# A change to a kernel

A Trainium2 kernel in raw Bass. Each change is traced through the code before it is run; then its result is given, and at the end why.

## The inputs

From the reference program:

~~~python
D_MODEL = 1024
BATCH = 1
SEQ = 256
DEPTH = 2
D_A = 512
CONV_WIDTH = 3
H_B = 4
DK_B = 128
DV_B = 128
D_BK = H_B * DK_B
D_BV = H_B * DV_B
HGRN_CHUNK = 16
G_C = 4
GC_CH = 128
D_C = G_C * GC_CH
SGU_CHUNK = 128
D_FF = 2816
N_EXPERTS = 8
TOP_K = 2
D_FF_EXPERT = 2816
N_DENSE = (DEPTH + 1) // 2
N_MOE = DEPTH // 2
N_IN = 3 * D_A + 2 * D_BK + 2 * D_BV + 2 * D_C + 3 * D_MODEL
EPS = 1e-6
LB_FLOOR = 1e-30
kernel_name = "hybrid_conv_hgrn2_gmlp_moe_adaln"
_drawn_inputs = setup_inputs
def setup_inputs(seed: int = 0) -> dict:
    key = jax.random.key(seed)
    ks = jax.random.split(key, 32)
    f32 = jnp.float32
    def nrm(k, shape, scale):
        return jax.random.normal(k, shape, f32) * scale
    return {
        "x": nrm(ks[0], (BATCH, SEQ, D_MODEL), 1.0),
        "c": nrm(ks[1], (BATCH, D_MODEL), 1.0),
        "ada_w": nrm(ks[2], (DEPTH, D_MODEL, 6 * D_MODEL), D_MODEL ** -0.5),
        "ada_b": nrm(ks[3], (DEPTH, 6 * D_MODEL), 0.02),
        "norm_mix_w": 1.0 + nrm(ks[4], (DEPTH, D_MODEL), 0.02),
        "norm_ffn_w": 1.0 + nrm(ks[5], (DEPTH, D_MODEL), 0.02),
        "w_in": nrm(ks[6], (DEPTH, D_MODEL, N_IN), D_MODEL ** -0.5),
        "conv_w": nrm(ks[7], (DEPTH, CONV_WIDTH, D_A), CONV_WIDTH ** -0.5),
        "hgrn_lb_logits": nrm(ks[8], (DEPTH, D_BK), 0.5),
        "hgrn_norm_w": 1.0 + nrm(ks[9], (DEPTH, D_BV), 0.02),
        "sgu_norm_w": 1.0 + nrm(ks[10], (DEPTH, D_C), 0.02),
        "sgu_w": nrm(ks[11], (DEPTH, G_C, SGU_CHUNK, SGU_CHUNK), SGU_CHUNK ** -0.5),
        "sgu_b": 1.0 + nrm(ks[12], (DEPTH, G_C, SGU_CHUNK), 0.1),
        "w_br_a": nrm(ks[13], (DEPTH, D_A, D_MODEL), D_A ** -0.5),
        "w_br_b": nrm(ks[14], (DEPTH, D_BV, D_MODEL), D_BV ** -0.5),
        "w_br_c": nrm(ks[15], (DEPTH, D_C, D_MODEL), D_C ** -0.5),
        "w_o": nrm(ks[16], (DEPTH, D_MODEL, D_MODEL), D_MODEL ** -0.5),
        "ffn_w1": nrm(ks[17], (N_DENSE, D_MODEL, D_FF), D_MODEL ** -0.5),
        "ffn_w3": nrm(ks[18], (N_DENSE, D_MODEL, D_FF), D_MODEL ** -0.5),
        "ffn_w2": nrm(ks[19], (N_DENSE, D_FF, D_MODEL), D_FF ** -0.5),
        "moe_router_w": nrm(ks[20], (N_MOE, D_MODEL, N_EXPERTS), D_MODEL ** -0.5),
        "moe_router_b": nrm(ks[21], (N_MOE, N_EXPERTS), 0.01),
        "moe_w1": nrm(ks[22], (N_MOE, N_EXPERTS, D_MODEL, D_FF_EXPERT), D_MODEL ** -0.5),
        "moe_w3": nrm(ks[23], (N_MOE, N_EXPERTS, D_MODEL, D_FF_EXPERT), D_MODEL ** -0.5),
        "moe_w2": nrm(ks[24], (N_MOE, N_EXPERTS, D_FF_EXPERT, D_MODEL), D_FF_EXPERT ** -0.5),
        "final_norm_w": 1.0 + nrm(ks[25], (D_MODEL,), 0.02),
    }
def setup_inputs(seed=0):
    import zlib
    import numpy as np
    out = dict(_drawn_inputs(seed))
    spreads = {}
    factors = {'hgrn_lb_logits': 3.821,
     'hgrn_norm_w': 14.009,
     'sgu_norm_w': 17.71,
     'moe_router_b': 33.455,
     'final_norm_w': 7.944,
     'norm_ffn_w': 3.29}
    for name, (base, spread) in spreads.items():
        noise = np.random.default_rng([zlib.crc32(name.encode()), seed]).standard_normal(out[name].shape)
        drawn = base * np.exp(spread * noise) if base else spread * noise
        out[name] = __import__('jax').numpy.asarray(drawn.astype(out[name].dtype))
    for name, factor in factors.items():
        out[name] = (out[name] * factor).astype(out[name].dtype)
    return out
~~~

## The kernel

This version passes the check below. Parts that the changes do not touch are left out, as marked.

~~~python
from contextlib import ExitStack
import concourse.bass as bass
from concourse import mybir
P = 128
F32 = mybir.dt.float32
F32R = mybir.dt.float32r
I32 = mybir.dt.int32
U32 = mybir.dt.uint32
U8 = mybir.dt.uint8
ALU = mybir.AluOpType
ACT = mybir.ActivationFunctionType
AX_X = mybir.AxisListType.X
T = 256
TT = T // P
D = 1024
KD = D // P
HB = 4
FF = 2816
NF = FF // P
NE = 8
DEPTH = 2
# ... lines 22 to 36 left out
BRANCHES = ["a", "c", "b"]
ADA_B, C_ROW, LB_ROW, NA_ROWS = 0, 96, 104, 112
NMIX, NFFN, CONV, HNW, SNW, NB_ROWS = 0, 16, 32, 56, 64, 72
PIECE = 1024
# ... lines 41 to 44 left out
RAW = 11
SPL = 6
AHEAD = SPL - 1
assert NPC % RAW == 0 and NPC % SPL == 0 and NPC % 3 == 0
# ... lines 49 to 60 stand in the diff
G_END = [sum(HID_PIECES[:g + 1]) for g in range(len(GROUPS))]
G_W1 = [G_END[g] - HID_PIECES[g] // 2 for g in range(len(GROUPS))]
GATHER_AT = HID + 8
LAST_TURN = 2
def unit_plan():
    plan = [(("x", j), "A") for j in range(4)] + [(("vec", 0), "A")]
# ... lines 67 to 81 left out
def event_plan():
    plan = []
    for l in range(DEPTH):
        plan += [((l, "norm1"), "A")]
        if l == 0:
# ... lines 87 to 94 stand in the diff
            plan += [("down0", "D"), ("down1", "D")]
    plan += [("gather0", "tokens")]
    return plan
UNITS = unit_plan()
EVENTS = event_plan()
UNIT_AT = {k: n for n, (k, _) in enumerate(UNITS)}
EVENT_AT = {k: n for n, (k, _) in enumerate(EVENTS)}
def unit_signals():
    used = direct = 0
    signal = {}
    for key, _ in UNITS:
        kind = key[1] if len(key) == 3 and isinstance(key, tuple) else key[0]
        if kind in ("i", "v", "ffn"):
            used += 4 if key[-1] % 2 == 0 else 0
            signal[key] = ("used", used, used)
        elif kind in HEAD_GROUPS or kind in ("gatea", "gateb", "gatec", "wo", "ya", "yb", "yc"):
            used += 1 if kind[0] == "y" else 2
# ... lines 112 to 118 stand in the diff
def dense_pieces():
    sections = iter(ADA_ORDER)
    out = []
    def section():
        s = next(sections)
        return [(("ada", k), "ada_w", s // 6, k * P, (s % 6) * D, PIECE) for k in range(KD)]
# ... lines 125 to 127 left out
    for k, piece in enumerate(zero):
        out.append(((("mod", 1 + DIRECT0.index(k)) if k in DIRECT0 else ("ada", k)),) + piece[1:])
    for l in range(DEPTH):
        for g in HEAD_GROUPS:
            if g in ("i", "v"):
# ... lines 133 to 146 stand in the diff
        out += [("split", "w_o", l, q * 512, 256 * j, 256) for j in range(4) for q in range(2)]
        if l == 0:
            ada = sum((section() for _ in FFN_ADA), [])
            for pair in range(NF // 2):
                out += [("split", w, 0, q * 512, 256 * pair, 256) for w in ("ffn_w1", "ffn_w3") for q in range(2)]
                out += ada[:FFN_TAKE[pair]]
                ada = ada[FFN_TAKE[pair]:]
# ... lines 154 to 160 stand in the diff
PIECES = dense_pieces()
RAW0 = len(PIECES)
SPLIT_POS = [pos for pos, p in enumerate(PIECES) if p[0] == "split"]
ADA_POS = [pos for pos, p in enumerate(PIECES) if p[0][0] in ("ada", "ada1")]
MOD_POS = [pos for pos, p in enumerate(PIECES) if p[0][0] == "mod"]
# ... lines 166 to 172 stand in the diff
def program(nc, x, c, ada_w, ada_b, norm_mix_w, norm_ffn_w, w_in, conv_w, lb_logits, hgrn_norm_w,
            sgu_norm_w, sgu_w, sgu_b, w_br_a, w_br_b, w_br_c, w_o, ffn_w1, ffn_w3, ffn_w2,
            router_w, router_b, moe_w1, moe_w3, moe_w2, final_norm_w, out):
    W_BR = {"a": w_br_a, "b": w_br_b, "c": w_br_c}
    with ExitStack() as ctx:
        def sb(name, shape, dt=F32):
            return ctx.enter_context(nc.sbuf_tensor(name, shape, dt))
        def sem(name):
            return ctx.enter_context(nc.semaphore(name))
# ... lines 182 to 185 left out
        raw = sb("raw", [P, RAW, PIECE])
        split = sb("split", [P, SPL, 2, PIECE], F32R)
        yS = sb("yS", [P, 2, HB, T], F32R)
        with ExitStack() as dense:
            hS = dense.enter_context(nc.sbuf_tensor("hS", [P, 2, KD, T], F32R))
            merged = dense.enter_context(nc.sbuf_tensor("merged", [P, KD, T], F32))
        hidE = sb("hidE", [P, 2, NF, CAP], F32R)
        xE = sb("xE", [P, 2, KD, CAP], F32R)
        sb("spare", [P, max(3 * KD * T - 2 * (NF + KD) * CAP, 0) + 2])
# ... lines 195 to 200 stand in the diff
        wT = sb("wT", [P, DEPTH, HB, P])
        sgub = sb("sgub", [P, DEPTH, HB, P])
        vecs = sb("vecs", [P, NA_ROWS + NB_ROWS])
        mod = sb("mod", [P, DEPTH, 48])
# ... lines 205 to 229 left out
        stored = sb("stored", [P, 1])
        mx8 = sb("mx8", [P, 2, 8])
        ix8 = sb("ix8", [P, 2, 8], U32)
# ... lines 233 to 239 stand in the diff
        wrow = AC.rearrange("p (l g s) -> p l g s", l=DEPTH, g=HB)
        htok = work[:, 0:2, :]
        oacc = work[:, 4:6, :]
        ye = work[:, 6, :]
# ... lines 244 to 249 left out
        fwbc = adacc[:, :]
        xrow1 = work[:, 9, :]
        yg = work[:, 0:4, :]
        xrows = nc.dram_tensor("token_rows", (XROWS, D), F32, kind="Internal").ap()
        yrows = nc.dram_tensor("expert_rows", (YROWS, D), F32, kind="Internal").ap()
        s_small = sem("small_loaded")
        s_x = sem("x_loaded")
# ... lines 257 to 263 stand in the diff
        s_mpc = sem("mod_piece_used")
        s_pool = sem("pool_step")
        s_const = sem("constants_ready")
        s_unit = sem("unit_ready")
        s_uA = sem("act_unit_emptied")
        s_uD = sem("dve_unit_emptied")
        s_ev = sem("event_ready")
        s_eA = sem("act_event_emptied")
        s_eD = sem("dve_event_emptied")
# ... lines 273 to 281 left out
        s_sig = sem("sigmoid_ready")
# ... lines 283 to 308 left out
        s_raw = [sem(f"piece{i}_loaded") for i in range(RAW)]
        s_hi = sem("act_high_parts")
        s_lo = sem("dve_low_parts")
        s_used = sem("pieces_used")
# ... lines 313 to 343 left out
        def _(sp):
            xr = x[0].rearrange("(t p) d -> p t d", p=P)
            sp.dma_start(xrow, xr).then_inc(s_x, 16)
# ... lines 347 to 350 left out
            def released(pos):
                use = PIECES[pos][0]
                if use == "split":
                    sp.wait_ge(s_lo, ordinal[pos] + 1)
                elif use[0] in ("ada", "ada1"):
# ... lines 356 to 367 stand in the diff
                    released(pos - RAW)
                k = PIECE // cols
                src = tensors[name][l, row:row + k * P, col:col + cols].rearrange("(k p) n -> p k n", p=P)
                sp.dma_start(raw[:, pos % RAW, :].rearrange("p (k n) -> p k n", k=k), src) \
                    .then_inc(s_raw[pos % RAW], 16)
                if pos in ZERO_AT:
                    sp.wait_ge(s_zero, 1)
                    table, row = ZERO_AT[pos]
                    sp.dma_start({"x": xrows, "y": yrows}[table][row:row + P, :], scf[:, 0:D]).then_inc(s_fill, 16)
# ... lines 377 to 386 left out
            def load_piece(n, k, src):
                slot = (RAW0 + n) % RAW
                sp.dma_start(raw[:, slot, :].rearrange("p (k n) -> p k n", k=k), src).then_inc(s_raw[slot], 16)
# ... lines 390 to 418 left out
        def _(pool):
            step = 0
            def link(ins):
                nonlocal step
                step += 1
                ins.then_inc(s_pool, 1)
                pool.wait_ge(s_pool, step)
# ... lines 426 to 440 left out
            pool.iota(ov[:, 1, :], pattern=[[CAP, JEX], [0, NE]], base=CAP, channel_multiplier=0,
                      allow_small_or_imprecise_dtypes=True).then_inc(s_const, 1)
# ... lines 443 to 456 stand in the diff
                for tt in range(TT):
                    pool.indirect_dma_start(xrows, bass.IndirectOffsetOnAxis(rowi[:, 0, 2 * k + tt:2 * k + tt + 1], 0),
# ... lines 459 to 473 left out
            for k in range(2):
                for tt in range(TT):
                    pool.indirect_dma_start(yg[:, 2 * k + tt, :], None, yrows,
                                            bass.IndirectOffsetOnAxis(rowi[:, 1, 2 * k + tt:2 * k + tt + 1], 0)) \
# ... lines 478 to 484 stand in the diff
                if n >= 4:
                    who = UNITS[n - 4][1]
                    pe.wait_ge(s_uA if who == "A" else s_uD, emptied(UNITS, n - 4, who))
                units[0] += 1
                return psU[n % 4]
            def open_event(key):
                n = events[0]
                assert EVENTS[n][0] == key, (key, EVENTS[n])
                if n >= 2:
                    who = EVENTS[n - 2][1]
                    pe.wait_ge(s_eA if who == "A" else s_eD, emptied(EVENTS, n - 2, who))
                events[0] += 1
                return psA[2 * (n % 2)], psA[2 * (n % 2) + 1]
            def mm(o, a, b, start, stop):
                return pe.matmul(o, a, b, start=start, stop=stop, skip_group_check=True)
            def next_split():
                n = pieces[0]
# ... lines 502 to 512 stand in the diff
                    last = mm(o, w[wp][:, cols:cols + P], (x or hS)[:, hp, k, :], first and (wp, hp) == PASSES[0],
                              end and (wp, hp) == PASSES[-1])
                return last
            def project(key, chunk=None):
                for j in range(2):
                    bank = open_unit(key(j))
                    for q in range(2):
# ... lines 520 to 526 left out
                        last.then_inc(s_used, 1)
                    yield j
            def project_rows(key):
                banks = [open_unit(key(tt)) for tt in range(TT)]
                for q in range(4):
# ... lines 532 to 538 left out
                    last.then_inc(s_used, 1)
                    if q % 2:
                        yield q // 2
            def stat_pair(bank, count, j):
                pe.wait_ge(s_sq, 4 * (count - 1) + j + 1)
                for k in range(2):
                    last = mm(bank[:, 0:T], ones[:, :], sig[:, j, k * T:(k + 1) * T], j == 0 and k == 0,
                              j == 3 and k == 1)
                if j == 3:
                    last.then_inc(s_ev, 1)
            def ada_sum(s):
                pe.wait_ge(s_afree, ADA_DONE[s])
                bank = open_unit(("mod", s)) if s in DOWN_ADA else open_event(("ada", s))[0]
                for k in range(KD):
                    last = mm(bank[:, k:k + 1], adacc[:, k * P:(k + 1) * P], ones[:, 0:1], True, True)
                last.then_inc(s_unit if s in DOWN_ADA else s_ev, 1)
            def ada_direct():
                def piece(bank, n, k, first, end):
                    pos = MOD_POS[n]
                    pe.wait_ge(s_raw[pos % RAW], 16 * (pos // RAW + 1))
# ... lines 559 to 563 left out
                bank, _ = open_event(("ada", 1))
# ... lines 565 to 568 left out
                last.then_inc(s_ev, 1)
                bank, _ = open_event(("ada", 0))
# ... lines 571 to 575 left out
            def level(l, j):
# ... lines 577 to 581 left out
                ks, qs = (KB, QB) if j == 0 else (KT, QT)
# ... lines 583 to 615 left out
            def mixer(l):
                if l == 0:
                    bank, _ = open_event((l, "norm1"))
# ... lines 619 to 640 left out
                for n, b in enumerate(BRANCHES):
# ... lines 642 to 644 left out
                    for j in range(4):
# ... lines 646 to 648 left out
                        w = next_split()
                        for m in range(2):
                            for k in range(4):
# ... lines 652 to 664 stand in the diff
                    for q in range(2):
                        w = next_split()
                        for m in range(2):
# ... lines 668 to 672 left out
                        last.then_inc(s_used, 1)
# ... lines 674 to 676 left out
            def dense_ffn():
                for pair in range(NF // 2):
                    banks = [open_unit(("ffn", 2 * pair + m)) for m in range(2)]
                    for which in range(2):
                        for q in range(2):
# ... lines 682 to 689 left out
                            last.then_inc(s_used, 1)
                    if pair in FFN_SUMS:
                        ada_sum(FFN_SUMS[pair])
                for key in ("down0", "down1"):
                    banks = open_event(key)
                    if key == "down0":
                        four = list(banks)
                    else:
# ... lines 698 to 725 stand in the diff
                pe.wait_ge(s_more, 16 * len(more_small))
                for l in range(DEPTH):
                    bank = open_unit(("wt", l))
                    for g in range(HB):
                        last = pe.transpose(bank[:, g * P:(g + 1) * P], wrow[:, l, g, :], ident[:, :])
                    last.then_inc(s_unit, 1)
            pe.wait_ge(s_const, 2)
            pe.wait_ge(s_x, 16)
            for j in range(4):
# ... lines 735 to 739 left out
                last.then_inc(s_unit, 1)
# ... lines 741 to 743 left out
            pe.transpose(bank[:, NA_ROWS:NA_ROWS + NB_ROWS], stackB[0:NB_ROWS, :],
                         ident[0:NB_ROWS, 0:NB_ROWS]).then_inc(s_unit, 1)
# ... lines 746 to 772 left out
            for j in range(2):
# ... lines 774 to 776 left out
                last.then_inc(s_unit, 1)
# ... lines 778 to 792 left out
            def scatter(j):
                tt, half = j // 2, j % 2
                mm(psU[j][:, :], gwT[0:CAP, tt * P:(tt + 1) * P], ye[0:CAP, half * 512:(half + 1) * 512],
                   True, True).then_inc(s_sct, 1)
# ... lines 797 to 803 stand in the diff
            with pe.Fori(0, n_items) as i:
                def piece(n, stationary, outs):
                    pe.wait_ge(s_lo, i * NPC + (NSPLIT + n + 1))
                    for xs, ws in ((0, 0), (0, 1), (1, 0)):
# ... lines 808 to 810 left out
                    last.then_inc(s_used, 1)
# ... lines 812 to 857 left out
        def _(act):
            step = [0]
            def link(ins):
                step[0] += 1
                ins.then_inc(s_a, 1)
                act.wait_ge(s_a, step[0])
            split_now = [0]
            def high_parts(upto):
                for n in range(split_now[0], min(upto, NSPLIT)):
                    pos = SPLIT_POS[n]
                    act.wait_ge(s_raw[pos % RAW], 16 * (pos // RAW + 1))
                    if n >= SPL:
                        act.wait_ge(s_used, n - SPL + 1)
                    copy(split[:, n % SPL, 0, :], raw[:, pos % RAW, :]).then_inc(s_hi, 1)
                split_now[0] = max(split_now[0], min(upto, NSPLIT))
            def unit(key):
                kind, count, used = SIGNAL[key]
                upto = used + AHEAD
# ... lines 876 to 882 stand in the diff
                return psU[UNIT_AT[key] % 4]
            def event(key):
                n = EVENT_AT[key]
                act.wait_ge(s_ev, n + 1)
                return psA[2 * (n % 2)], psA[2 * (n % 2) + 1]
            def copy(o, i):
                return act.activation(o, i, ACT.Copy)
            for dst, src in stacks:
                act.dma_start(dst, src).then_inc(s_small, 16)
            for j in range(4):
                copy(xT[:, 2 * j:2 * j + 2, :].rearrange("p a b -> p (a b)"), unit(("x", j))[:, :]).then_inc(s_uA, 1)
            copy(vecs[:, :], unit(("vec", 0))[:, 0:NA_ROWS + NB_ROWS]).then_inc(s_uA, 1)
            act.wait_ge(s_uA, 5)
            act.activation(cact[:, :], vecs[:, C_ROW:C_ROW + KD], ACT.Sigmoid).then_inc(s_cact, 1)
            act.wait_ge(s_lbsig, 1)
            act.activation(lbs[:, 1, 0, :], lbs[:, 1, 1, :], ACT.Sigmoid).then_inc(s_cact, 1)
# ... lines 899 to 908 stand in the diff
                        act.wait_ge(s_uD, emptied(UNITS, UNIT_AT[(l, "wo", j)], "D"))
                    elif l and j % 2 == 0:
                        act.wait_ge(s_dx, j // 2 + 1)
                    elif l:
                        act.wait_ge(s_eD, emptied(EVENTS, EVENT_AT[f"down{j // 2}"], "D"))
                    act.activation(sig[:, j, :], xT[:, 2 * j:2 * j + 2, :].rearrange("p a b -> p (a b)"),
# ... lines 915 to 921 stand in the diff
                    act.wait_ge(s_xr, KD * (2 * l + second) + k + 1)
                    sh = 24 * second + k
                    experts = (l, second) == (1, 1)
# ... lines 925 to 930 left out
            def mixer(l):
# ... lines 932 to 935 left out
                for g in HEAD_GROUPS:
                    for j in range(2):
# ... lines 938 to 940 left out
                        if g == "f":
                            act.activation(half(FB, j), bank[:, :], ACT.Sigmoid)
                            act.activation(half(KB, j), bank[:, :], ACT.Sigmoid, scale=-1.0).then_inc(s_uA, 1)
# ... lines 944 to 960 left out
                for n, b in enumerate(BRANCHES):
                    for j in range(4):
                        bank = unit((l, "gate" + b, j))
                        if n == 0:
                            act.wait_ge(s_uD, emptied(UNITS, UNIT_AT[(l, "g", 1)], "D"))
                        elif n == 1:
                            act.wait_ge(s_uD, emptied(UNITS, UNIT_AT[(l, "ya", j)], "D"))
                        else:
                            act.wait_ge(s_mg, 8 * l + j + 1)
                        act.activation(sig[:, j, :], bank[:, :], ACT.Sigmoid).then_inc(s_uA, 1)
                        if j == 0:
                            act.wait_ge(s_y, 3 * l + {"a": 1, "c": 2, "b": 3}[b])
                            src = {"a": AH, "c": UB, "b": YB}[b]
                            copy(yS[:, 0, :, :].rearrange("p a b -> p (a b)"), src).then_inc(s_yh, 1)
                high_parts(SIGNAL[l, "gateb", 3][2] + 4 + 4)
                for j in range(4):
                    act.wait_ge(s_mg, 8 * l + 4 + j + 1)
                    copy(hS[:, 0, 2 * j:2 * j + 2, :].rearrange("p a b -> p (a b)"),
# ... lines 979 to 987 stand in the diff
                act.wait_ge(s_raw[pos % RAW], i * (16 * NPC // RAW) + 16 * (pos // RAW + 1))
                act.wait_ge(s_used, i * NPC + (USED0 + n - SPL + 1))
                copy(split[:, (NSPLIT + n) % SPL, 0, :], raw[:, pos % RAW, :]).then_inc(s_hi, 1)
            for n in range(SPL):
# ... lines 992 to 994 left out
            act.activation(prob[:, 2:4], cur[:, 0:2], ACT.Sigmoid, scale=-1.0).then_inc(s_prob, 1)
            for key, dst in (("htok", htok), ("xtok", oacc)):
                for j in range(4):
                    copy(dst[:, j // 2, (j % 2) * 512:(j % 2 + 1) * 512], unit((key, j))[:, :]).then_inc(s_uA, 1)
            for j in range(2):
                copy(g2bc[:, j * 512:(j + 1) * 512], unit(("g2", j))[:, :]).then_inc(s_uA, 1)
# ... lines 1001 to 1033 left out
            copy(gwT[0:CAP, :], psU[0][0:CAP, 0:T]).then_inc(s_gate, 1)
            for tt in range(TT):
                act.wait_ge(s_add, 2 * tt + 2)
                act.activation(work[:, 8 + tt, :], oacc[:, tt, :], ACT.Square, accum_out=vst[:, tt:tt + 1]).then_inc(s_a, 1)
# ... lines 1038 to 1041 left out
        def _(dve):
            step = [0]
            def link(ins):
                step[0] += 1
                ins.then_inc(s_v, 1)
            def settle():
                dve.wait_ge(s_v, step[0])
            split_now = [0]
            def low_parts(upto):
                for n in range(split_now[0], min(upto, NSPLIT)):
                    dve.wait_ge(s_hi, n + 1)
                    TTN(split[:, n % SPL, 1, :], raw[:, SPLIT_POS[n] % RAW, :],
                        split[:, n % SPL, 0, :].bitcast(F32), ALU.subtract).then_inc(s_lo, 1)
                split_now[0] = max(split_now[0], min(upto, NSPLIT))
# ... lines 1056 to 1063 stand in the diff
                return psU[UNIT_AT[key] % 4]
            def lows_beside(key):
                low_parts(SIGNAL[key][2] + AHEAD - 1)
            def unit_done(key):
                dve.wait_ge(s_uD, emptied(UNITS, UNIT_AT[key], "D"))
            def event(key):
                n = EVENT_AT[key]
                dve.wait_ge(s_ev, n + 1)
# ... lines 1072 to 1102 left out
            def product(s, k):
                n = ADA_DONE[s] - KD + k
                pos = ADA_POS[n]
                dve.wait_ge(s_raw[pos % RAW], 16 * (pos // RAW + 1))
                if k == 0:
                    if s > 1:
                        last = [t for t in ADA_ORDER if t != 1]
                        last = last[last.index(s) - 1]
                        dve.wait_ge(*((s_unit, SIGNAL["mod", last][1]) if last in DOWN_ADA else
                                      (s_ev, EVENT_AT[("ada", last)] + 1)))
                    TS(adacc[:, :], raw[:, pos % RAW, :], cact[:, 0:1], None, ALU.mult).then_inc(s_afree, 1)
                else:
                    dve.wait_ge(s_afree, n)
                    STT(adacc[:, :], raw[:, pos % RAW, :], cact[:, k:k + 1], adacc[:, :], ALU.mult, ALU.add).then_inc(s_afree, 1)
            def modulate(s):
                l, part = s // 6, s % 6
                unit_sum = s in DOWN_ADA
                bank = unit(("mod", s)) if unit_sum else event(("ada", s))[0]
                dst = mod[:, l, 8 * part:8 * part + 8]
                TTN(dst, bank[:, 0:KD], vecs[:, ADA_B + 8 * s:ADA_B + 8 * s + 8],
                    ALU.add).then_inc(s_uD if unit_sum else s_eD, 1)
                if part in (1, 4):
                    second = part // 4
                    if unit_sum:
                        unit_done(("mod", s))
                    else:
                        dve.wait_ge(s_eD, emptied(EVENTS, EVENT_AT[("ada", s)], "D"))
                    w = BV + (NFFN if second else NMIX) + KD * l
                    STT(wm[:, l, second, :], dst, 1.0, vecs[:, w:w + KD], ALU.add, ALU.mult).then_inc(s_mod, 1)
# ... lines 1132 to 1152 left out
            def norm_low(l, second, first):
                dve.wait_ge(s_hh, 4 * (2 * l + second) + first // 2 + 1)
                dve.wait_ge(s_xr, KD * (2 * l + second) + first + 2)
# ... lines 1156 to 1165 left out
            def prepare(l, j):
                h = 2 ** (j - 1)
                F, G, q, k, qt, kt = (b.rearrange("p (n c h) -> p n c h", c=2, h=h) for b in (FB, GB, QB, KB, QT, KT))
                if j > 1:
                    dve.wait_ge(s_ev, EVENT_AT[(l, "lev", j - 1)] + 1)
                settle()
                if j == 1:
                    link(dve.tensor_copy(kt[:, :, 0, :], k[:, :, 0, :]))
                else:
                    link(TTN(kt[:, :, 0, :], k[:, :, 0, :], G[:, :, 0, :], ALU.mult))
                TTN(qt[:, :, 1, :], q[:, :, 1, :], F[:, :, 1, :], ALU.mult).then_inc(s_qk, 1)
                if j == NLEV - 1:
# ... lines 1178 to 1186 left out
            def keep_scores(l, j):
# ... lines 1188 to 1190 left out
                else:
                    dve.wait_ge(s_eD, emptied(EVENTS, EVENT_AT[(l, "lev", j - 1)], "D"))
# ... lines 1193 to 1199 left out
            def gated(l, g, j, dst):
                bank = unit((l, g, j))
                dve.wait_ge(s_sig, SIG0[l] + {"q": 0, "g": 2}[g] + j + 1)
                TTN(half(dst, j), sig[:, j, :], bank[:, :], ALU.mult).then_inc(s_uD, 1)
            SIG0 = [0, 4 + NF]
            def turn_gating():
                for l in range(DEPTH):
# ... lines 1207 to 1209 left out
                    ins.then_inc(s_uD, 1)
            def mixer(l):
                if l == 0:
                    for n in range(START_ADA):
                        pos = ADA_POS[n]
                        which, k = PIECES[pos][0]
                        dve.wait_ge(s_raw[pos % RAW], 16 * (pos // RAW + 1))
                        out_, src = adacc[:, :] if which == "ada" else ada1, raw[:, pos % RAW, :]
                        if k == 0:
                            ins = TS(out_, src, cact[:, 0:1], None, ALU.mult)
                        else:
                            dve.wait_ge(s_afree, n)
# ... lines 1222 to 1230 stand in the diff
                    if h % 2 == 0:
                        lows_beside((l, "f", h // 2))
                    dve.wait_ge(s_uA, emptied(UNITS, UNIT_AT[(l, "f", h // 2)], "A"))
# ... lines 1234 to 1246 left out
                for j in range(2):
                    bank = unit((l, "ah", j))
                    dve.wait_ge(s_uA, emptied(UNITS, UNIT_AT[(l, "ac", j)], "A"))
                    TTN(half(AC, j), half(AC, j), bank[:, :], ALU.mult).then_inc(s_uD, 1)
# ... lines 1251 to 1271 left out
                for j in range(2):
# ... lines 1273 to 1278 left out
                    TS(half(VTOK, j), bank[:, :], vst[:, 4 + j:5 + j], None, ALU.mult).then_inc(s_uD, 1)
# ... lines 1280 to 1291 left out
                ins.then_inc(s_eD, 1)
                dve.wait_ge(s_eD, emptied(EVENTS, EVENT_AT[(l, "sgu")], "D"))
                dve.wait_ge(s_uA, emptied(UNITS, UNIT_AT[(l, "u", 1)], "A"))
# ... lines 1295 to 1306 stand in the diff
                link(dve.reciprocal(OSD, OSD))
                gated(l, "g", 1, GS)
                settle()
# ... lines 1310 to 1312 left out
                TTN(half(YB, 1), half(OSD, 1), banks[1][:, :], ALU.mult).then_inc(s_eD, 1)
                settle()
                dve.wait_ge(s_eD, emptied(EVENTS, EVENT_AT[(l, "o")], "D"))
# ... lines 1316 to 1322 left out
                def branch_low(n):
                    dve.wait_ge(s_yh, 3 * l + n + 1)
                    src = {"a": AH, "c": UB, "b": YB}[BRANCHES[n]]
                    TTN(yS[:, 1, :, :].rearrange("p a b -> p (a b)"), src,
                        yS[:, 0, :, :].rearrange("p a b -> p (a b)").bitcast(F32), ALU.subtract).then_inc(s_yl, 1)
                def merged_low(j):
                    dve.wait_ge(s_mh, 4 * l + j + 1)
                    TTN(hS[:, 1, 2 * j:2 * j + 2, :], merged[:, 2 * j:2 * j + 2, :],
                        hS[:, 0, 2 * j:2 * j + 2, :].bitcast(F32), ALU.subtract).then_inc(s_ml, 1)
                branch_low(0)
                for n, b in enumerate(BRANCHES):
# ... lines 1334 to 1337 left out
                    for j in range(4):
                        bank = unit((l, "y" + b, j))
                        dve.wait_ge(s_uA, emptied(UNITS, UNIT_AT[(l, "gate" + b, j)], "A"))
                        m = merged[:, 2 * j:2 * j + 2, :].rearrange("p a b -> p (a b)")
                        if n == 0:
                            TTN(m, sig[:, j, :], bank[:, :], ALU.mult).then_inc(s_uD, 1)
                        else:
                            TTN(sig[:, j, :], sig[:, j, :], bank[:, :], ALU.mult).then_inc(s_uD, 1)
# ... lines 1346 to 1348 left out
                            TTN(m, m, sig[:, j, :], ALU.add).then_inc(s_mg, 1)
                            if n == 2 and j:
# ... lines 1351 to 1363 stand in the diff
                        ch = 2 * j + m
                        ins = STT(xT[:, ch, :], bank[:, m * T:(m + 1) * T], mod[:, l, 16 + ch:17 + ch], xT[:, ch, :],
                                  ALU.mult, ALU.add)
                        if m:
                            ins.then_inc(s_uD, 1)
                        else:
                            link(ins)
                settle()
# ... lines 1372 to 1384 stand in the diff
                        if done % KD == 0 and done:
# ... lines 1386 to 1398 stand in the diff
                        dve.wait_ge(s_dn, e + 1)
                        banks = [psA[2 * (EVENT_AT[f"down{e}"] % 2) + b] for b in range(2)]
                    elif m == 2:
# ... lines 1402 to 1405 left out
                    if m == 3:
                        ins.then_inc(s_eD, 1)
# ... lines 1408 to 1413 left out
            dve.wait_ge(s_eD, emptied(EVENTS, EVENT_AT["down1"], "D"))
            mixer(1)
            def item_low(i, n):
                dve.wait_ge(s_hi, i * NPC + (NSPLIT + n + 1))
                slot = (NSPLIT + n) % SPL
                TTN(split[:, slot, 1, :], raw[:, (RAW0 + n) % RAW, :], split[:, slot, 0, :].bitcast(F32),
                    ALU.subtract).then_inc(s_lo, 1)
# ... lines 1421 to 1624 left out
~~~

## The check

Each version is built for the chip and then run in the instruction-level simulator with its race detector on. The run must end, and the outputs must be finite and agree with the reference within bounds. A version can fail by a data race, a semaphore race, a deadlock, NaN or inf, wrong values, a read of memory that it has not written, or a refusal by the build. The simulator fills memory that was never written with NaN and refuses most reads of bytes that still belong to an earlier tile.

## Change 1, to the kernel above

~~~diff
--- before.py
+++ after.py
@@ -49,12 +49,14 @@
 NADA = 6 * DEPTH
 DIRECT1, DIRECT0 = [5], [3, 7]
 ADA_ORDER = [0, 1, 2, 3, 4, 5, 6, 7, 11, 8, 9, 10]
-FFN_ADA = [5, 6, 7, 11]
-DOWN_ADA = [8, 9, 10]
-BANKWISE = NF - 4
-DOWN_TAKE = [2, 2, 1, 1, 1, 1] * 3 + [0] * (NF - 18)
+FFN_ADA = [5, 6, 7]
+DOWN_ADA = [11]
+LAST_ROWS = 3
+BANKWISE = NF - LAST_ROWS
+MOD_AT = 18
+DOWN_TAKE = [int(f % 2 == 0 and f < 2 * KD) for f in range(NF)]
 assert sum(DOWN_TAKE) == KD * len(DOWN_ADA)
-FFN_TAKE = [4, 4] + [3] * 8 + [0]
+FFN_TAKE = [3, 3, 2] * 3 + [0, 0]
 assert sum(FFN_TAKE) == KD * len(FFN_ADA)
 FFN_SUMS = {next(p for p in range(NF // 2) if sum(FFN_TAKE[:p + 1]) >= KD * (n + 1)) + 1: s
             for n, s in enumerate(FFN_ADA)}
@@ -87,8 +89,7 @@
             plan += [(("ada", 1), "D"), (("ada", 0), "D")]
         plan += [((l, "lev", j), "D") for j in range(NLEV)]
         plan += [((l, "sgu"), "D"), ((l, "o"), "D"), ((l, "ostat"), "A")]
-        if l == 0:
-            plan += [(("ada", s), "D") for s in (2, 3, 4)]
+        plan += [(("ada", 6 * l + s), "D") for s in (2, 3, 4)]
         plan += [((l, "norm2"), "A")]
         if l == 0:
             plan += [(("ada", s), "D") for s in FFN_ADA]
@@ -112,7 +113,9 @@
             signal[key] = ("used", used, used)
         else:
             direct += 1
+            used += MOD_AT if kind == "mod" else 0
             signal[key] = ("direct", direct, used)
+            used += NF - MOD_AT if kind == "mod" else 0
     return signal, used
 SIGNAL, NSPLIT = unit_signals()
 USED0 = NSPLIT
@@ -133,14 +136,14 @@
                 out += [("split", "w_in", l, q * 256, COLS[g], 512) for q in range(4)]
             else:
                 out += [("split", "w_in", l, q * 512, COLS[g] + 256 * j, 256) for j in range(2) for q in range(2)]
-            if l == 0 and g == "f":
+            if g == "f":
                 two = section()
                 out += two[:4]
-            if l == 0 and g == "u":
+            if g == "u":
                 out += two[4:]
         for b in BRANCHES:
             gates = [("split", "w_in", l, q * 512, GATE0[b] + 256 * j, 256) for j in range(4) for q in range(2)]
-            ada = section() if l == 0 and b != BRANCHES[0] else []
+            ada = section() if b != BRANCHES[0] else []
             for q, gate in enumerate(gates):
                 out += [gate] + ada[q:q + 1]
             out += [("split", "w_br_" + b, l, 0, 256 * j, 256) for j in range(4)]
@@ -154,7 +157,7 @@
             assert not ada
             ada = sum((section() for _ in DOWN_ADA), [])
             for f in range(NF):
-                out += [(("down", f), "ffn_w2", 0, f * P, 0, PIECE)] + ada[:DOWN_TAKE[f]]
+                out += [("split", "ffn_w2", 0, f * P, 0, PIECE)] + ada[:DOWN_TAKE[f]]
                 ada = ada[DOWN_TAKE[f]:]
     assert next(sections, None) is None
     return out
@@ -166,7 +169,7 @@
 START_ADA = 2 * KD - len(DIRECT1 + DIRECT0)
 ADA_DONE = {s: START_ADA + KD * n for n, s in enumerate(s for s in ADA_ORDER if s != 1)}
 ZERO_AT = {SPLIT_POS[NSPLIT - 4 * (3 * len(BRANCHES) + 2) + 8 + 2 * n]: b for n, b in enumerate(ZERO_BLOCKS)}
-DIRECT_POS = [pos for pos, p in enumerate(PIECES) if p[0][0] == "down"]
+FFN_END = SIGNAL["ffn", NF - 1][2]
 assert len(SPLIT_POS) == NSPLIT and len(ADA_POS) == NADA * KD - len(DIRECT1 + DIRECT0)
 def emptied(plan, upto, who):
     return sum(1 for _, w in plan[:upto + 1] if w == who)
@@ -195,6 +198,9 @@
         adacc = sb("adacc", [P, D])
         xT = sb("xT", [P, KD, T])
         sig = sb("sig", [P, 4, 512])
+        with ExitStack() as ffn:
+            hid_hi = ffn.enter_context(nc.sbuf_tensor("hid_hi", [P, NF + 2, T], F32R))
+            hid_16 = ffn.enter_context(nc.sbuf_tensor("hid_16", [P, 16, T], F32R))
         work = sb("work", [P, 10, 1024])
         sc = sb("sc", [P, 3, HB, P])
         masks = sb("masks", [P, NLEV - 1, P], U8)
@@ -233,7 +239,8 @@
         ov = sb("ov", [P, 8, NE * JEX])
         FB, KB, QB, GB, QT, KT, ITOK, AB, AC, AH = (work[:, j, :] for j in range(10))
         VTOK, UB, GS, YB, OSQ, OSD = AB, AC, KB, FB, KT, QT
-        hidden0 = work[:, 0:6, :].rearrange("p a b -> p (a b)")[:, 0:NF * T].rearrange("p (f t) -> p f t", t=T)
+        hid_lo = [hid_16[:, f, :] for f in range(16)] \
+            + [yS[:, f // HB, f % HB, :] for f in range(NF - 16)]
         xrow = sig[:, :, :].rearrange("p a b -> p (a b)").rearrange("p (t d) -> p t d", t=TT)
         stackA = merged[:, 0, 0:P]
         stackB = merged[:, 1, 0:P]
@@ -257,7 +264,8 @@
         s_more = sem("later_small_loaded")
         s_fw = sem("finalw_loaded")
         s_out = sem("out_stored")
-        s_down = sem("down_piece_used")
+        s_fhi = sem("ffn_tile_high")
+        s_flo = sem("ffn_tile_low")
         s_dn = sem("down_first_bank_of_pair_ready")
         s_dx = sem("down_first_bank_of_pair_added")
         s_afree = sem("ada_products")
@@ -356,12 +364,8 @@
                     sp.wait_ge(s_afree, ada_n[pos] + 1)
                 elif use == ("mod", len(MOD_POS) - 1):
                     sp.wait_ge(s_ev, EVENT_AT[("ada", 0)] + 1)
-                elif use[0] == "mod":
+                else:
                     sp.wait_ge(s_mpc, use[1] + 1)
-                elif use[1] < NF - 1:
-                    sp.wait_ge(s_down, use[1] + 1)
-                else:
-                    sp.wait_ge(s_ev, EVENT_AT["down1"] + 1)
             sp.wait_ge(s_small, 16 * len(stacks))
             for pos, (_, name, l, row, col, cols) in enumerate(PIECES):
                 if pos >= RAW:
@@ -443,14 +447,14 @@
             pool.memset(sc[:, :, :, :], 0.0).then_inc(s_sc, 1)
             pool.wait_ge(s_ev, EVENT_AT[(0, "o")] + 1)
             pool.memset(sc[:, :, :, :], 0.0).then_inc(s_sc, 1)
-            pool.wait_ge(s_unit, SIGNAL["mod", 10][1])
-            pool.dma_start(fwbc, final_norm_w.rearrange("(a d) -> a d", a=1).to_broadcast([P, D])).then_inc(s_fw, 16)
             pool.wait_ge(s_ev, EVENT_AT[(1, "o")] + 1)
             pool.memset(sc[:, :, :, :], 0.0).then_inc(s_zero, 1)
             pool.wait_ge(s_zero, 1)
             pool.wait_ge(s_fill, 16 * len(ZERO_BLOCKS))
             pool.dma_start(yrows[YROWS - 1:YROWS, :], scf[0:1, 0:D]).then_inc(s_yst, 16)
             pool.memset(stored[:, :], 0.0).then_inc(s_ye, 1)
+            pool.wait_ge(s_ev, EVENT_AT[("ada", 10)] + 1)
+            pool.dma_start(fwbc, final_norm_w.rearrange("(a d) -> a d", a=1).to_broadcast([P, D])).then_inc(s_fw, 16)
             pool.wait_ge(s_idx, 1)
             pool.wait_ge(s_uA, emptied(UNITS, UNIT_AT[("htok", 3)], "A"))
             for k in range(2):
@@ -478,7 +482,7 @@
                         .then_inc(s_ygl, 16)
         @block.tensor
         def _(pe):
-            units, events, pieces, direct = [0], [0], [0], [0]
+            units, events, pieces = [0], [0], [0]
             def open_unit(key):
                 n = units[0]
                 assert UNITS[n][0] == key, (key, UNITS[n])
@@ -502,11 +506,6 @@
                 pieces[0] += 1
                 pe.wait_ge(s_lo, n + 1)
                 return split[:, n % SPL, 0, :], split[:, n % SPL, 1, :]
-            def next_direct():
-                pos = DIRECT_POS[direct[0]]
-                direct[0] += 1
-                pe.wait_ge(s_raw[pos % RAW], 16 * (pos // RAW + 1))
-                return raw[:, pos % RAW, :]
             PASSES = ((0, 0), (0, 1), (1, 0))
             def tile(o, w, k, cols, first, end, x=None):
                 for wp, hp in PASSES:
@@ -652,13 +651,12 @@
                                 last = tile(bank[:, m * T:(m + 1) * T], w, k, k * 256 + m * P,
                                             m == 0 and k == 0, k == 3, yS)
                         last.then_inc(s_used, 1)
-                    if l == 0 and n < 2:
-                        ada_sum(2 + n)
+                    if n < 2:
+                        ada_sum(6 * l + 2 + n)
                 def chunk_m(k):
                     if k % 2 == 0:
                         pe.wait_ge(s_ml, 4 * l + k // 2 + 1)
-                if l == 0:
-                    ada_sum(4)
+                ada_sum(6 * l + 4)
                 stat, _ = open_event((l, "norm2"))
                 for j in range(4):
                     bank = open_unit((l, "wo", j))
@@ -698,28 +696,33 @@
                         four += list(banks)
                 def down(f, w, ms):
                     for m in ms:
-                        last = mm(four[m // 2][:, (m % 2) * T:(m % 2 + 1) * T], w[:, m * P:(m + 1) * P],
-                                  hidden0[:, f, :], f == 0 and m % 2 == 0, f == NF - 1)
+                        for wp, hp in PASSES:
+                            last = mm(four[m // 2][:, (m % 2) * T:(m % 2 + 1) * T], w[wp][:, m * P:(m + 1) * P],
+                                      hid_lo[f] if hp else hid_hi[:, f, :], f == 0 and m % 2 == 0 and (wp, hp) == (0, 0),
+                                      f == NF - 1 and (wp, hp) == PASSES[-1])
                     return last
                 for f in range(BANKWISE):
-                    w = next_direct()
-                    if f % 2 == 0:
-                        pe.wait_ge(s_uD, emptied(UNITS, UNIT_AT[("ffn", f + 1)], "D"))
-                    down(f, w, range(KD)).then_inc(s_down, 1)
-                    if f in (6, 12, 17):
-                        ada_sum(DOWN_ADA[f // 6 - 1 if f < 17 else 2])
-                pe.wait_ge(s_uD, emptied(UNITS, UNIT_AT[("ffn", NF - 1)], "D"))
-                ws = [next_direct() for _ in range(BANKWISE, NF)]
+                    pe.wait_ge(s_flo, f + 1)
+                    w = next_split()
+                    down(f, w, range(KD)).then_inc(s_used, 1)
+                    if f == MOD_AT - 1:
+                        ada_sum(DOWN_ADA[0])
+                pe.wait_ge(s_flo, NF)
+                ws = [next_split() for _ in range(BANKWISE, NF)]
                 for j in range(4):
                     if j == 3:
                         stat, _ = open_event((1, "norm1"))
                         for jj in range(2):
                             stat_pair(stat, 3, jj)
                     for f, w in zip(range(BANKWISE, NF), ws):
-                        last = down(f, w, (2 * j, 2 * j + 1))
-                        if j == 3 and f < NF - 1:
-                            last.then_inc(s_down, 1)
-                    last.then_inc(s_dn if j % 2 == 0 else s_ev, 1)
+                        if j == 3:
+                            down(f, w, (6,))
+                            last = down(f, w, (7,))
+                            last.then_inc(s_used if f < NF - 1 else s_ev, 1)
+                        else:
+                            last = down(f, w, (2 * j, 2 * j + 1))
+                    if j < 3:
+                        last.then_inc(s_dn if j % 2 == 0 else s_ev, 1)
                 for jj in range(2, 4):
                     stat_pair(stat, 3, jj)
             def turn_gating():
@@ -797,7 +800,7 @@
             pe.wait_ge(s_sel, 1)
             pe.wait_ge(s_uA, emptied(UNITS, UNIT_AT[("htok", 3)], "A"))
             gather(open_event("gather0")).then_inc(s_ev, 1)
-            assert (units[0], events[0], pieces[0], direct[0]) == (len(UNITS), len(EVENTS), NSPLIT, len(DIRECT_POS))
+            assert (units[0], events[0], pieces[0]) == (len(UNITS), len(EVENTS), NSPLIT)
             pe.wait_ge(s_uA, emptied(UNITS, len(UNITS), "A"))
             pe.wait_ge(s_items, 1)
             n_items = pe.value_load(nitem[0:1, 0:1], min_val=NE, max_val=MAXI)
@@ -876,7 +879,7 @@
                 if "gate" in str(key):
                     upto = min(upto, SIGNAL[key[0], key[1], 3][2] + 4)
                 elif key[0] == "ffn":
-                    upto = min(used + 4, SIGNAL["ffn", NF - 1][2])
+                    upto = used + 4
                 if used:
                     high_parts(upto)
                 act.wait_ge(s_used if kind == "used" else s_unit, count)
@@ -899,10 +902,10 @@
             def std(o, i, n):
                 return act.activation(o, i, ACT.Sqrt, scale=1.0 / n, bias=eps[:, :])
             def norm(l, second):
-                used = SIGNAL[l, "wo", 3][2] if second else SIGNAL["ffn", NF - 1][2] if l else 0
+                used = SIGNAL[l, "wo", 3][2] if second else FFN_END + NF if l else 0
                 std(early[:, 2 * l + second:2 * l + second + 1], eps[:, :], 1)
                 if l and not second:
-                    high_parts(used + SPL)
+                    high_parts(used + SPL - LAST_ROWS)
                 for j in range(4):
                     if second:
                         high_parts(SIGNAL[l, "wo", j][2] + AHEAD)
@@ -915,7 +918,7 @@
                                    ACT.Square).then_inc(s_sq, 1)
                 bank, _ = event((l, "norm2" if second else "norm1"))
                 std(rstd[:, :], bank[:, 0:T], D).then_inc(s_eA, 1)
-                high_parts(used + (SPL if l or second else 4))
+                high_parts(used + (SPL if second else 4))
                 if not (l or second):
                     act.wait_ge(s_eD, emptied(EVENTS, EVENT_AT[("ada", 0)], "D"))
                 for k in range(KD):
@@ -979,9 +982,16 @@
                          merged[:, 2 * j:2 * j + 2, :].rearrange("p a b -> p (a b)")).then_inc(s_mh, 1)
                 norm(l, 1)
             mixer(0)
+            def ffn_high(f):
+                act.wait_ge(s_uD, emptied(UNITS, UNIT_AT[("ffn", f)], "D"))
+                copy(hid_hi[:, f, :], sig[:, f % 4, T:2 * T]).then_inc(s_fhi, 1)
             for f in range(NF):
                 bank = unit(("ffn", f))
-                act.activation(sig[:, f % 4, 0:T], bank[:, 0:T], ACT.Sigmoid).then_inc(s_sig, 1)
+                act.activation(sig[:, f % 4, 0:T], bank[:, 0:T], ACT.Silu).then_inc(s_sig, 1)
+                if f:
+                    ffn_high(f - 1)
+            ffn_high(NF - 1)
+            high_parts(FFN_END + NF)
             mixer(1)
             def item_high(i, n):
                 pos = RAW0 + n
@@ -1056,8 +1066,6 @@
             def unit(key):
                 kind, count, used = SIGNAL[key]
                 upto = used + AHEAD - 1
-                if key[0] in ("ffn", "mod"):
-                    upto = min(upto, SIGNAL["ffn", NF - 1][2])
                 if used:
                     low_parts(upto)
                 dve.wait_ge(s_used if kind == "used" else s_unit, count)
@@ -1222,9 +1230,8 @@
                             ins = STT(out_, src, cact[:, k:k + 1], out_, ALU.mult, ALU.add)
                         ins.then_inc(s_afree, 1)
                 norm(l, 0)
-                if l == 0:
-                    for k in range(4):
-                        product(2, k)
+                for k in range(4):
+                    product(6 * l + 2, k)
                 settle()
                 link(dve.memset(GB, 1.0))
                 for h in range(HB):
@@ -1295,12 +1302,11 @@
                 TTN(UB, UB, YB, ALU.mult).then_inc(s_y, 1)
                 lows_beside((l, "u", 1))
                 def ada_part(n, ks):
-                    gates = SIGNAL[(0, "gate" + BRANCHES[n], 0)][2] - 2
-                    if l == 0:
-                        for k in ks:
-                            if n:
-                                low_parts(gates + k + 1)
-                            product(2 + n, k)
+                    gates = SIGNAL[(l, "gate" + BRANCHES[n], 0)][2] - 2
+                    for k in ks:
+                        if n:
+                            low_parts(gates + k + 1)
+                        product(6 * l + 2 + n, k)
                 ada_part(0, range(4, KD))
                 gated(l, "g", 0, GS)
                 dve.wait_ge(s_eA, emptied(EVENTS, EVENT_AT[(l, "ostat")], "A"))
@@ -1351,13 +1357,10 @@
                                 merged_low(j - 1)
                             if n == 2 and j == 3:
                                 merged_low(3)
-                    if l == 0 and n < 2:
-                        modulate(2 + n)
-                if l:
-                    unit_done(("mod", 8))
-                else:
-                    modulate(4)
-                    dve.wait_ge(s_eD, emptied(EVENTS, EVENT_AT[("ada", 2)], "D"))
+                    if n < 2:
+                        modulate(6 * l + 2 + n)
+                modulate(6 * l + 4)
+                dve.wait_ge(s_eD, emptied(EVENTS, EVENT_AT[("ada", 6 * l + 2)], "D"))
                 for j in range(4):
                     bank = unit((l, "wo", j))
                     for m in range(2):
@@ -1372,13 +1375,16 @@
                 unit_done((l, "wo", 3))
                 norm(l, 1)
             mixer(0)
+            def ffn_low(f):
+                dve.wait_ge(s_fhi, f + 1)
+                TTN(hid_lo[f], sig[:, f % 4, T:2 * T], hid_hi[:, f, :].bitcast(F32), ALU.subtract).then_inc(s_flo, 1)
             done = 0
             for f in range(NF):
                 bank = unit(("ffn", f))
                 dve.wait_ge(s_sig, 4 + f + 1)
-                link(TTN(sig[:, f % 4, 0:T], sig[:, f % 4, 0:T], bank[:, 0:T], ALU.mult))
-                settle()
-                TTN(hidden0[:, f, :], sig[:, f % 4, 0:T], bank[:, T:2 * T], ALU.mult).then_inc(s_uD, 1)
+                TTN(sig[:, f % 4, T:2 * T], sig[:, f % 4, 0:T], bank[:, T:2 * T], ALU.mult).then_inc(s_uD, 1)
+                if f:
+                    ffn_low(f - 1)
                 if f % 2:
                     pair = f // 2
                     for _ in range(FFN_TAKE[pair]):
@@ -1386,13 +1392,17 @@
                             modulate(FFN_ADA[done // KD - 1])
                         product(FFN_ADA[done // KD], done % KD)
                         done += 1
+            ffn_low(NF - 1)
             modulate(FFN_ADA[-1])
-            for s in DOWN_ADA:
-                for k in range(KD):
-                    product(s, k)
-                modulate(s)
-            dve.wait_ge(s_eD, emptied(EVENTS, EVENT_AT[("ada", 11)], "D"))
-            low_parts(SIGNAL["ffn", NF - 1][2] + SPL)
+            done = 0
+            for f in range(NF):
+                low_parts(FFN_END + f + 1)
+                for _ in range(DOWN_TAKE[f]):
+                    product(DOWN_ADA[0], done)
+                    done += 1
+            modulate(DOWN_ADA[0])
+            dve.wait_ge(s_eD, emptied(EVENTS, EVENT_AT[("ada", 5)], "D"))
+            low_parts(FFN_END + NF + SPL - LAST_ROWS)
             for e in range(2):
                 for m in range(4):
                     if m == 0:
~~~

### Trace

1. Hunks in order.
 - Ada constants: `FFN_ADA=[5,6,7]`, `DOWN_ADA=[11]`, `LAST_ROWS=3`, `BANKWISE=19`, `MOD_AT=18`, new take lists.
 - `event_plan`: ada 8, 9, 10 become layer 1 events.
 - `unit_signals`: `mod` adds 18, then 4, to `used`.
 - `dense_pieces`: layer 1 gets ada sections; the `ffn_w2` rows become `split` pieces.
 - `FFN_END` replaces `DIRECT_POS`.
 - SBUF: `hid_hi`, `hid_16` in a closed stack before `work`; `hid_lo` also uses `yS`.
 - Semaphores: `s_down` goes; `s_fhi`, `s_flo` come.
 - SP `released` loses the down cases.
 - Pool: the `fwbc` load moves after event ada 10.
 - PE: `next_direct` removed; ada sums in both layers; `down` in three passes, with new `s_used` increments.
 - ACT: `unit` cap, `norm` look-ahead, Silu, `ffn_high`.
 - DVE: `unit` cap, products and modulates of 8..10, `ffn_low`, a down loop of `low_parts` and products.

2. Space and aliasing. `hid_hi` is 24 x 256 x 4 = 24 KiB and `hid_16` is 16 KiB, together the 40 KiB of `work` (10 x 4 KiB), so nothing grows. `hid_16` lies over `work` 6..9 (ITOK, AB, AC, AH). Are their mixer(0) readers done? `ffn_low(0)` follows on DVE every `y` unit and `branch_low`, which waited `s_yh`. The PE uses of ITOK precede event `o`. The bytes are free.

3. `yS[:, f // HB, f % HB, :]` for 0..5 gives (0,0)..(1,1), in range. Its PE readers ended with unit (0,"yb",3), which DVE waited for long before f = 16. Mixer(1) rewrites `yS` after event norm1 of layer 1, whose last `stat_pair` is issued behind all down matmuls; the Trainium skill's TensorE page says matmuls complete in program order. Closed.

4. `sig` halves. At f, ACT writes `sig[:, f%4, 0:T]` and increments `s_sig`; DVE waits `4+f+1`, writes `T:2*T`, increments `s_uD`; ACT's `ffn_high(f)` waits for that, copies, increments `s_fhi`; DVE's `ffn_low(f)` waits `f+1`. For f = 4 on slot 0, ACT's Silu follows `ffn_high(2)`, and DVE's write follows its own `ffn_low(0)`, now before f = 4. Both are ordered. The product takes a single PSUM operand. Silu times the second half equals the old sigmoid product, and no DVE result is read unsettled there.

5. Ada order. `FFN_TAKE` sums 3,6,8,11,14,16,19,22,24, so `FFN_SUMS` is {3:5, 6:6, 9:7}. At f = 7 DVE's `modulate(5)` waits for the PE sum issued after pair 3, whose units are already complete. `product(11,0)` waits for event ada 7; `product(8,0)` waits for unit mod 11; 9 and 10 wait for events 8 and 9. Sections are consumed 0..7, 11, 8, 9, 10, matching `ADA_ORDER`. The reader `mod[:, l, 16+ch]` in layer 1 is part 2, s = 8, guarded by the wait on ada 8. `fwbc` overwrites `adacc` only after event ada 10, its last PE read.

6. Does the raw ring stall at the FFN to down boundary? DVE's last `ffn` units run `low_parts(FFN_END+4)`. The stream is pair 10 (4), d0, a, d1, d2, a, d3; d3 minus 11 lies in pair 9, already released. During down, DVE does product k after low part 2k+1, and ada piece k follows down row 2k in `PIECES`. ACT's `high_parts(FFN_END+22)` last waits `s_used >= FFN_END+17-1`, which PE reaches with row 15. The `mod` sum sits after row 17, with products finished by row 14. No stall.

7. The last three rows. `ws` holds pieces +19, +20, +21 (relative to FFN_END) in three slots, while ACT's `high_parts(used + SPL - LAST_ROWS)` prepares up to +24, needing `s_used` of +19, which 19 rows provide. `open_event((1,"norm1"))` needs down0 emptied, and DVE can do that from `s_dn` and the j = 1 `s_ev`. The s_ev count for down0 and down1 is one each. Closed.

8. How many `s_used` increments does down give? Lines: `down(f, w, range(KD)).then_inc(s_used, 1)` for f = 0..18, that is 19. Then at j = 3:
 `last.then_inc(s_used if f < NF - 1 else s_ev, 1)`
 f = 19 and 20 go to `s_used`; f = 21 goes to `s_ev`. `down(f, w, (6,))` carries no increment, and j < 3 raises only `s_dn` or `s_ev`. The sum is 21.

9. What do the waiters expect? `used += MOD_AT`, then `used += NF - MOD_AT`: 22. The assertion `len(SPLIT_POS) == NSPLIT` also counts 22 `split` rows, and `pieces[0] == NSPLIT` too. Could a left-out line make up the difference? Those lines are unchanged and served the previous version, in which down took no part in `s_used`; the `dense_ffn` down section is printed whole and `stat_pair` raises only `s_ev`. So from layer 1 on, `s_used` is one short of every `SIGNAL` count.

10. Following it. After down, `s_used` = FFN_END+21. ACT's `high_parts(used + 4)` in `norm(1,0)` waits at most for +20 and passes. The first layer 1 unit with two pieces has count +24, but after its two pieces the semaphore is +23. The wait passes only if PE goes on to the next unit's first piece. It can do so for some units, delayed by one piece, wherever PE is not itself waiting on that consumer.

11. The end is not escapable. For `(1,"wo",3)`, DVE runs `dve.wait_ge(s_used, NSPLIT)` through `unit` (the last splits before the items are wo's two per j). PE has by then issued all NSPLIT pieces and made NSPLIT-1 increments. The next `s_used` comes from `piece` inside `pe.Fori`, behind `pe.wait_ge(s_uA, ...)`, the `htok` units and `s_items`, all of which need DVE to pass wo 3, norm and gating. A cycle exists: DVE waits for PE, PE for ACT and DVE.

12. Could wrong data or a race come earlier? The shortage only makes waits stricter, so no slot is overwritten early. In `down`, `start` holds for f = 0, even m, pass (0,0) only, so each bank is cleared once and the second half overwrites on clear bits; `stop` is on the last pass. The values look right. Operands are F32R on both sides.

13. Weighing: the aliasing, the `sig` halves, ada order and raw ring hold. The missing `s_used` for row 21 occurs on every schedule, and the count NSPLIT is never reached before the item loop. The forecast is a hang in layer 1, at the latest at its `wo` unit 3.

Verdict before the run: it deadlocks (chance of passing: 4 in 100).

### Result

The version read memory that it had not written, or went out of bounds.

~~~text
RuntimeError: Attempt to read data for sbuf tensor work (id: 19) accessed memory that's potentially conflicting with
  - hid_hi (line 202, 
~~~

## Trying a fix

The message, cut after "line 202,", names a read of `work` whose bytes still belong to `hid_hi`. `hid_hi` is 24 KiB over `work` rows 0..5, so its tiles 16..21 cover `QT` and half of `KT`. `prepare` writes only `kt[:, :, 0, :]` and `qt[:, :, 1, :]`; `level` likely reads whole blocks and `keep_scores` masks the rest. Previously `hidden0` was a view of `work`, so layer 1's stale halves still belonged to it. Replacing it with a separate tensor set this off. Layer 1 must write both rows before level 1; beside the `GB` memset, all down matmuls are past and `settle` follows. Steps 8 to 11 found the missing `s_used` for row 21: the next free matmul behind it, in `stat_pair` 2, can carry it.

~~~diff
--- before.py
+++ after.py
@@ -546,4 +546,5 @@
                 if j == 3:
                     last.then_inc(s_ev, 1)
+                return last
             def ada_sum(s):
                 pe.wait_ge(s_afree, ADA_DONE[s])
@@ -725,5 +726,7 @@
                         last.then_inc(s_dn if j % 2 == 0 else s_ev, 1)
                 for jj in range(2, 4):
-                    stat_pair(stat, 3, jj)
+                    last = stat_pair(stat, 3, jj)
+                    if jj == 2:
+                        last.then_inc(s_used, 1)
             def turn_gating():
                 pe.wait_ge(s_more, 16 * len(more_small))
@@ -1234,4 +1237,7 @@
                     product(6 * l + 2, k)
                 settle()
+                if l:
+                    link(dve.memset(QT, 0.0))
+                    link(dve.memset(KT, 0.0))
                 link(dve.memset(GB, 1.0))
                 for h in range(HB):
~~~

`QT` and `KT` become owned and finite before `prepare(1, 1)`, whose `settle` covers both memsets. `stat_pair` 2 needs only `s_dx`, not event down1, and raises the 22nd `s_used` after row 21's last read; nothing before it needs that count. No space is added. The risks are a left-out user of either row before the levels, another partly written row under `hid_hi` or `hid_16`, and a further fault later in layer 1. Chance of passing: 77 in 100.

The patched version passed the check.

The pass bears out the patch as a whole; no run tested the memsets or the `s_used` hunk alone, and the patched version was not run on a chip. The stale columns are rewritten, not exempted. It costs DVE two memsets; `prepare` at j = 1 could also hold them. "needs only `s_dx`" is false: ACT's square for j = 1 comes first, waiting for `down0`. The reader in `level` was guessed, since its matmul lines are left out. The `s_used` hunk writes no byte of `work`, so only the memsets of `QT` and `KT` can have removed the reported read.

## Why change 1 failed

The check refuses most reads under one tensor's name of bytes last written under another's. `hidden0`, a view of `work`, gave the stale columns the right name. A chip has no tensor names. It would read finite hidden values there, as with `hidden0`, and the kept scores were right with those. For this read, likely only the checker objects, so the memsets likely serve the check alone. The `s_used` hunk mends a count that a chip would also need. Second rule: a counted wait needs increments that add up to its count.

The trace in hindsight. Step 2 went wrong. It tested only "`work` 6..9" and only old readers, closing with "The bytes are free". It never asked what mixer(1) reads from `work` 0..5 before fully writing it.

Steps 8 to 11 recount correctly: 19 + 2 = 21 increments of `s_used` against 22 pieces. The failing run stopped before that could be seen, so the hang was not run. The patched version supplies the 22nd behind `stat_pair` 2, so its pass does not show what the shortage alone would have done. That fault was likely real, but later than the reported read. Step 12 did ask whether something fails earlier, but weighed only the split slots and the arithmetic of `down`, not the first reads of `work` in layer 1. Step 13 then repeated the false result of step 2 ("the aliasing" holds) and forecast the hang.

To carry over. When a change moves data from a view of a buffer to a separately named tensor over the same bytes, list each later tile of that buffer that is not wholly written before it is read, and check that every column read has been rewritten under its own name.
